# A change to a kernel

A Trainium2 kernel in raw Bass. Each change is traced through the code before it is run; then its result is given, and at the end why.

## The inputs

From the reference program:

~~~python
D_MODEL = 1024
BATCH = 1
SEQ = 512
DEPTH = 1
SB_HEADS = 8
SB_HEAD_DIM = 64
SB_WIDTH = SB_HEADS * SB_HEAD_DIM
SB_BLOCK = 128
POOL_WINDOWS = (2, 4, 8, 16)
POOL_GROUPS = 4
POOL_GROUP_DIM = 64
POOL_WIDTH = POOL_GROUPS * POOL_GROUP_DIM
GM_GROUPS = 4
GM_GROUP_DIM = 64
GM_WIDTH = GM_GROUPS * GM_GROUP_DIM
GM_CHUNK = 128
N_BRANCH = 3
D_FF = 4 * D_MODEL
RMS_EPS = 1e-6
IN_SIZES = (SB_WIDTH, SB_WIDTH, SB_WIDTH, POOL_WIDTH, GM_WIDTH, GM_WIDTH, N_BRANCH * D_MODEL)
D_IN = sum(IN_SIZES)
IN_SPLITS = tuple(int(s) for s in np.cumsum(IN_SIZES)[:-1])
GRID_W = 64
CTX_LEN = 256
N_MOD = 6
DIFF_HEADS = 4
DIFF_DH = 64
DIFF_VD = 2 * DIFF_DH
ATTN_WIDTH = DIFF_HEADS * DIFF_VD
HY_WIDTH = D_MODEL - ATTN_WIDTH
HY_ORDER = 2
HY_DIRS = 2
HY_EMB_DIM = 33
HY_BANDS = (HY_EMB_DIM - 1) // 2
HY_FILTER_ORDER = 64
HY_DECAY_TARGET = 1e-2
HY_FAST_DECAY_PCT = 0.3
HY_SLOW_DECAY_PCT = 1.5
Q_COLS = DIFF_HEADS * 2 * DIFF_DH
K_COLS = Q_COLS
V_COLS = ATTN_WIDTH
D_FF_2 = 2816
def setup_inputs(seed=0):
    out = dict(first_inputs(seed))
    for name, value in second_inputs(seed + 1).items():
        if name != "x":
            out[name + "_2"] = value
    return out
def setup_inputs(seed=0):
    import zlib
    import numpy as np
    out = dict(_drawn_inputs(seed))
    spreads = {}
    factors = {'gm_gain': 4.725,
     'b_spatial': 3.06,
     'ctx_2': 5.292,
     'c_ctx_2': 3.176,
     'b_mod_2': 7.126,
     'norm_mix_2': 8.0,
     'norm_ffn_2': 8.0,
     'lam_q1_2': 64.0,
     'lam_k1_2': 8.0,
     'lam_q2_2': 23.056,
     'lam_k2_2': 8.0,
     'subln_2': 40.313,
     'hy_conv_b_2': 43.025,
     'hy_b1_2': 3.642,
     'hy_b2_2': 2.741,
     'hy_freq_2': 8.0,
     'hy_norm_2': 39.978,
     'ffn_conv_b_2': 44.365,
     'final_norm_2': 2.799}
    for name, (base, spread) in spreads.items():
        noise = np.random.default_rng([zlib.crc32(name.encode()), seed]).standard_normal(out[name].shape)
        drawn = base * np.exp(spread * noise) if base else spread * noise
        out[name] = __import__('jax').numpy.asarray(drawn.astype(out[name].dtype))
    for name, factor in factors.items():
        out[name] = (out[name] * factor).astype(out[name].dtype)
    return out
~~~

## The kernel

This version passes the check below. Parts that the changes do not touch are left out, as marked.

~~~python
import numpy as np
import concourse.bass as bass
from concourse import mybir
from concourse.alu_op_type import AluOpType as ALU
from contextlib import ExitStack
F32 = mybir.dt.float32
F32R = mybir.dt.float32r
ACT = mybir.ActivationFunctionType
P = 128
S = 512
D = 1024
CHUNK = 2048
# ... lines 13 to 18 stand in the diff
MAGIC = 12582912.0
GATES = (8, 20)
# ... lines 21 to 25 left out
    def pack(blocks, kind="w"):
# ... lines 27 to 63 left out
    for hf in range(2):
# ... lines 65 to 109 left out
PLAN = plan()
UNITS, AT, MODS = [], {}, []
# ... lines 112 to 122 left out
NU = len(UNITS)
LAST_UNIT = {j: u for u, (j, _, _) in enumerate(UNITS)}
PRE = [u for u, (j, _, _) in enumerate(UNITS) if PLAN[j][0] == "pre"]
RAW_AT = {}
for _u in range(NU):
    for _i, _m in enumerate(MODS):
        if _m[2] == _u:
            for _h in range(2):
                RAW_AT["mod", _i, _h] = len(RAW_AT)
# ... lines 132 to 140 stand in the diff
class Waits:
    def __init__(self, engine, signal):
        self.engine, self.find, self.past = engine, signal, {}
    def wait_ge(self, name, n):
        s, before = self.find(name)
        if n > 0 and self.past.get(s.name, 0) < before + n:
            self.past[s.name] = before + n
            self.engine.wait_ge(s, before + n)
# ... lines 149 to 160 left out
BEFORE_IT = {f"{n}_{kind}": (kind, sum(k for _, k in names[:i]))
             for kind, names in SHARED.items() for i, (n, _) in enumerate(names)}
CHAINS = {"p_turn": (("p_n1", 8), ("p_n2", 8), ("p_n3", 8), ("p_n5", 4), ("p_n4", 8)),
# ... lines 164 to 170 stand in the diff
          "p_wide": (("p_o", 8), ("p_fo", 16), ("p_o2", 8), ("p_dn", 17)),
          "p_subn": (("p_sn", 4),),
          "high": (("qk_hi", 8), ("mx_hi", 4), ("ot_hi", 4), ("ef_hi", 4), ("g_hi", 12), ("ff_hi", 32), ("qk2_hi", 8),
                   ("ys_hi", 16), ("ug_hi", 22)),
# ... lines 175 to 182 stand in the diff
          "v_x": (("x2", 4), ("x1", 4), ("fin", 4)),
          "v_add": (("o2_xv", 2), ("dn_xv", 3)),
# ... lines 185 to 195 stand in the diff
BEFORE_IT.update({n: (kind, sum(k for _, k in names[:i]))
                  for kind, names in CHAINS.items() for i, (n, _) in enumerate(names)})
def lows(u):
    if u in PRE:
        return f"d_pre{u % SLOTS}", 32 * sum(1 for v in PRE if v <= u and v % SLOTS == u % SLOTS)
    n = sum(1 for v in POOL_LOW if v <= u)
    return ("lo_pool", n) if u in POOL_LOW else ("lo_dve", highs(u) - n)
def highs(u):
    return u + 1 - sum(1 for v in PRE if v <= u)
def mod_steps():
    out, n = [], 0
    for _, m, _ in MODS:
# ... lines 208 to 212 left out
def program(nc, a):
    ctx = ExitStack()
    with ctx:
        base = (nc.sbuf_base + 63) // 64 * 64
        names, sems, BANK = {}, {}, {}
        def at(name, kb, shape, dt=F32):
            names[name] = names.get(name, 0) + 1
            return nc.alloc_sbuf_tensor_at(f"{name}_{names[name]}", shape, dt, offset=base + int(kb * 1024))
# ... lines 221 to 225 left out
        def sem(name):
            return signal(name)[0]
# ... lines 228 to 232 left out
        HTh, HTl = at("HTh", 16, [P, 8, S], F32R), at("HTl", 32, [P, 8, S], F32R)
        TAB = [[at("tab", k, [P, 2, UNIT], F32R) for k in ks] for ks in ((128, 136), (32, 96))]
        RAW = [at("raw", 48 + 4 * i, [P, UNIT]) for i in range(RAWS)]
        WH = [at("wh", 64 + 4 * i, [P, UNIT], F32R) for i in range(SLOTS)]
        WL = [at("wl", 80 + 4 * i, [P, UNIT], F32R) for i in range(SLOTS)]
        FFh, FFl = at("FFh", 96, [P, 16, S], F32R), at("FFl", 128, [P, 16, S], F32R)
# ... lines 239 to 256 left out
        YS = [(at("ysh", k, [P, 2, S], F32R), at("ysl", k + 4, [P, 2, S], F32R)) for k in (0, 8, 168)]
# ... lines 258 to 263 stand in the diff
        TMP = at("TMP", 176, [P, 8, S])
# ... lines 265 to 270 left out
        SMT = at("small", 206.125, [P, 160])
# ... lines 272 to 274 left out
        PS = ctx.enter_context(nc.psum_tensor("PS", [P, 8, S], F32))
# ... lines 276 to 279 left out
        MOD, MODC, SILU = SMT[:, 0:48], SMT[:, 48:64], SMT[:, 64:80]
        AX, AC, AFF = SMT[:, 80:88], SMT[:, 88:96], SMT[:, 96:104]
        LAM, SUBG, LR, SUBR = SMT[:, 104:105], SMT[:, 105:106], SMT[:, 106:110], SMT[:, 110:158]
# ... lines 283 to 286 left out
        def T(k, n=S):
            return TMP[:, k, 0:n]
        def pp(name, i=0, n=1):
            return PPT[:, PP[name][0] + i:PP[name][0] + i + n]
        def f32(x):
            return x.bitcast(F32)
# ... lines 293 to 307 left out
        DIFF = [(h, qb) for h in range(4) for qb in range(4)]
# ... lines 309 to 311 left out
        CONV = ((0, slice(1, 256), slice(0, 255)), (2, slice(0, 255), slice(1, 256)),
# ... lines 313 to 334 left out
        def LOW_DONE(key, k):
# ... lines 336 to 341 stand in the diff
            return slice(256 * hf, 256 * hf + 256)
# ... lines 343 to 348 left out
        def tensor_program(engine):
# ... lines 350 to 352 left out
            at_unit = [-1]
            fresh = [False]
            turns = [tuple(range(8))]
            def bank(key, s, n, among=None):
                among = among or turns[0]
                i = place.get(among, -1) + 1
                place[among] = i
                b = among[i % len(among)]
                if drained[b] is not None:
                    e.wait_ge(drained[b][0], drained[b][1])
                drained[b] = (s, n)
                BANK[key] = b
                return b
            def mm(out, l, r, start, stop):
                return nc.tensor.matmul(out, l, r, start=start, stop=stop, skip_group_check=True)
            def used(i):
                if fresh[0]:
                    fresh[0] = False
                    i.then_inc(sem("w_used"), 1)
            def mm3(out, l, r, start, stop):
                used(mm(out, l[0], r[0], start, False))
                mm(out, l[0], r[1], False, False)
# ... lines 375 to 399 stand in the diff
                for j, k in enumerate(ks):
                    m = mm3(PS[:, b, :], weights(name, k * P, c, occ), xs(k), k == 0, k == ks[-1] and j == len(ks) - 1)
# ... lines 402 to 522 left out
                                m.then_inc(sem("p_sc"), 1)
# ... lines 524 to 773 left out
                r.then_inc(sem("p_ds"), 1)
# ... lines 775 to 916 left out
                            m.then_inc(sem("p_o2"), 1)
# ... lines 918 to 931 left out
                        m.then_inc(sem("p_n4"), 1)
# ... lines 933 to 944 left out
            def up_low(m, q):
                c, out = HALF(0), PS[:, BANK["up", m, q], HALF(0)]
                for k in KT:
                    _, w = (weights if (m, q, k) == (0, 0, 0) else held)("ffn_w_up_2", k * P, 2816 * q + m * P)
# ... lines 949 to 959 left out
            for m, q in FIRST:
                c = HALF(1)
                for k in KT:
                    e.wait_ge(*LOW_HALF(k, 1))
                    i = mm3(PS[:, BANK["up", m, q], c], weights("ffn_w_up_2", k * P, 2816 * q + m * P),
                            (HTh[:, k, c], HTl[:, k, c]), k == 0, k == 7)
# ... lines 966 to 973 stand in the diff
                            i = mm3(PS[:, b, :], weights("ffn_w_up_2", k * P, 2816 * q + m * P), HT(k), k == 0, k == 7)
                        i.then_inc(sem("p_up"), 1)
# ... lines 976 to 983 left out
        def scalar_program(engine):
            e = Waits(engine, signal)
# ... lines 986 to 999 stand in the diff
            def root(out, sums, dim, s, count):
                e.wait_ge(s, count)
# ... lines 1002 to 1018 left out
            def first(k):
                if k < 4:
                    weights(unit("w_in", 0, 1536 + k * P) + SLOTS - 1)
                    e.wait_ge("p_proj", k + 1)
                    ps = PS[:, BANK["proj", k], :]
# ... lines 1024 to 1039 left out
                        **({"scale": 0.125} if j < 4 else {})).then_inc(sem("qk_hi"), 1)
# ... lines 1041 to 1047 left out
                    act(T((4, 5, 4)[k]), T(3), ACT.Sin).then_inc(sem("f_sin"), 1)
# ... lines 1049 to 1289 left out
                act(dh, T(2 + r % 3), ACT.Copy, **({"scale": 0.125} if r < 4 else {})).then_inc(sem("qk2_hi"), 1)
# ... lines 1291 to 1301 left out
                    engine.dma_start(a["xs"].rearrange("(t p) d -> p t d", p=P), X[:, :, :]).then_inc(sem("d_xs"), 16)
# ... lines 1303 to 1338 left out
                    accum_out=ND[n % 4][:, 2 + m:3 + m]).then_inc(sem("df_e"), 1)
# ... lines 1340 to 1398 left out
            for o in range(2):
                for f in range(4):
                    weights(unit("dft_f", 128, f * P, o) + SLOTS - 1)
                    if f == 0 and o == 0:
                        e.wait_ge("sub_v", 4)
                        act(SUBR[:, 16:32], SUBR[:, 16:32], ACT.Sqrt, scale=2.0 ** -8,
                            bias=1e-6 * 2.0 ** -8).then_inc(sem("sub_rt"), 1)
# ... lines 1406 to 1440 left out
            engine.dma_start(X[:, :, :], a["xs"].rearrange("(t p) d -> p t d", p=P)).then_inc(sem("d_xb"), 16)
# ... lines 1442 to 1446 left out
            for k in range(4):
                e.wait_ge("p_n5", k + 1)
                act(O3h[:, k, :], PS[:, BANK["n5", k], :], ACT.Copy, scale=pp("hy_norm_2", k)).then_inc(sem("n5_hi"), 1)
# ... lines 1450 to 1455 left out
            def shifted_half(hf):
# ... lines 1457 to 1469 stand in the diff
                    if k == 3 and hf == 0:
# ... lines 1471 to 1479 left out
            for i in range(4):
# ... lines 1481 to 1484 left out
                else:
# ... lines 1486 to 1509 stand in the diff
                            for c, s in ((0, 7), (1, 12)):
                                cols = slice(256 * c, 256 * c + 256)
# ... lines 1512 to 1517 left out
                            act(half(Y, 3, 0), half(Y, 3, 0), ACT.Copy, scale=NL[:, 23:24]).then_inc(sem("fin_a"), 1)
# ... lines 1519 to 1526 left out
        def vector_program(engine):
            e = Waits(engine, signal)
            tt, ts, stt = nc.vector.tensor_tensor, nc.vector.tensor_scalar, nc.vector.scalar_tensor_tensor
            low, summed = [0], [0]
            def modulation(i, h):
                _, m, _ = MODS[i]
                j, c = RAW_AT["mod", i, h], 2 * m + h
                r = RAW[j % RAWS][:, :]
                e.wait_ge(f"d_raw{j % RAWS}", 16 * (j // RAWS + 1))
                e.wait_ge("d_sc", 16)
                if m < 8:
# ... lines 1538 to 1540 left out
                    e.wait_ge("mod_acc", MOD_STEPS[i] - 4 + 2 * h)
                    stt(TMP[:, 6:8, :].rearrange("p a n -> p (a n)"), r, 1.0, BC[0][:, :], ALU.mult, ALU.mult,
# ... lines 1543 to 1558 stand in the diff
                    low[0] += 1
            for i in range(4):
# ... lines 1561 to 1563 left out
                ts(Y[:, i, :], X[:, i, :], N1[:, 12 + i:13 + i], None, ALU.mult).then_inc(sem("n1_xn"), 1)
            e.wait_ge("d_c", 16)
            for k in KT:
                e.wait_ge("n1_hi", k + 1)
                stt(HTl[:, k, :], PS[:, BANK["n1", k], :], pp("g_mix_pre", k), f32(HTh[:, k, :]), ALU.mult,
                    ALU.subtract).then_inc(sem("n1_lo"), 1)
# ... lines 1570 to 1585 left out
            def filter_layer(l):
                ps, y, n = PS[:, BANK["filt", l], :], T(3), T((4, 5, 4)[l])
# ... lines 1588 to 1651 left out
                stt(x, z, 0.0, x, ALU.max, ALU.add).then_inc(sem("sb_sp"), 1)
# ... lines 1653 to 1655 left out
                nc.vector.tensor_copy(SPH[h % 2][:, o], x).then_inc(sem("sb_ph"), 1)
# ... lines 1657 to 1947 left out
                    nc.vector.reduce_max(r[:, m:m + 1], s, axis=mybir.AxisListType.X, negate=True).then_inc(sem("df_mx"), 1)
# ... lines 1949 to 1952 left out
                nc.vector.reciprocal(q, r[:, 2:4]).then_inc(sem("df_r"), 1)
                e.wait_ge("df_r", 2 * n + 1)
                e.wait_ge("lam_v", 5)
                ts(r[:, 4:5], r[:, 2:3], q[:, 1:2], LAM, ALU.mult, ALU.mult).then_inc(sem("df_r"), 1)
# ... lines 1957 to 2056 left out
            def out_2(i, n):
                q = 4 * n + i
                x = half(X, i, n)
                e.wait_ge("p_o2", q + 1)
# ... lines 2061 to 2068 left out
            def shifted_half(hf):
                c = HALF(hf)
                def close(k):
# ... lines 2072 to 2085 stand in the diff
                    if k == 3 and hf == 0:
                        total(N4, 2, "n4_v", "o2_sq")
                for k in (6, 7):
                    close(k)
            def scaled_n4(i):
                factor(N4, i, "n4_v", "n4_rt")
                ts(XN4[:, i, :], X[:, i, :], N4[:, 20 + i:21 + i], None, ALU.mult).then_inc(sem("n4_xn"), 1)
# ... lines 2093 to 2112 left out
            def last_tile():
# ... lines 2114 to 2116 left out
                for c in range(2):
                    cols, wide = slice(256 * c, 256 * c + 256), slice(S + 256 * c, S + 256 * c + 256)
                    e.wait_ge("p_dn", 16 + c)
# ... lines 2120 to 2129 left out
                e.wait_ge("nl_rt", 4)
                nc.vector.reciprocal(NL[:, 23:24], NL[:, 19:20]).then_inc(sem("nl_v"), 1)
# ... lines 2132 to 2152 stand in the diff
                        x = half(X, i, n)
                        if c == 15:
                            last_tile()
                            continue
                        e.wait_ge("p_dn", c + 1)
# ... lines 2158 to 2170 left out
        def gpsimd_program(engine):
            e = Waits(engine, signal)
# ... lines 2173 to 2185 stand in the diff
            def load_pre(u):
                k, i = u % SLOTS, PRE.index(u)
                e.wait_ge("w_used", u - SLOTS + 1)
                engine.dma_start(WH[k][:, :], a["wd"][i, 0]).then_inc(sem(f"d_pre{k}"), 16)
                engine.dma_start(WL[k][:, :], a["wd"][i, 1]).then_inc(sem(f"d_pre{k}"), 16)
# ... lines 2191 to 2206 left out
            nc.gpsimd.memset(DEC[0:1, :].rearrange("p (o d c) -> p o d c", o=2, d=2)[:, :, 1, :], 0.0).then_inc(sem("dec0"), 1)
# ... lines 2208 to 2215 left out
                    tt(T(k), T(3), T(5), op).then_inc(sem("tap_ed"), 1)
# ... lines 2217 to 2220 left out
                tt(dst[pr, j, sh:], src[pr, j, sh:], src[pr, j, :S - sh], ALU.add).then_inc(sem("pg"), 1)
                e.wait_ge("pg", grown[0] + 1)
                nc.gpsimd.tensor_copy(dst[pr, j, 0:sh], src[pr, j, 0:sh]).then_inc(sem("pg"), 1)
# ... lines 2224 to 2235 left out
                tt(src[pr, j, 0:16], src[pr, j, 0:16], cnt[pr, j, :], ALU.mult).then_inc(sem("pg"), 1)
# ... lines 2237 to 2239 left out
                                    fill=0.0, base=0, channel_multiplier=-1).then_inc(sem("pg"), 1)
# ... lines 2241 to 2252 left out
                tt(z, z, GU[:, j, :], ALU.mult).then_inc(sem("mx_gu"), 1)
# ... lines 2254 to 2264 left out
                tt(BC[m][:, S:], EG[3 * m + 1], EG[3 * m + 2], ALU.add).then_inc(sem("eg_add"), 1)
# ... lines 2266 to 2268 left out
                tt(x[0], x[0], x[1], ALU.add).then_inc(sem("g_add"), 1)
                e.wait_ge("g_mul", 3 * q + 3)
                e.wait_ge("g_add", 2 * q + 1)
                tt(x[0], x[0], x[2], ALU.add).then_inc(sem("g_add"), 1)
# ... lines 2273 to 2335 left out
            for hf in range(2):
# ... lines 2337 to 2349 stand in the diff
                    e.wait_ge("n4_xn", 4)
# ... lines 2351 to 2353 left out
        def sync_program(engine):
            e = Waits(engine, signal)
            loaded = [0]
            def load():
                n = loaded[0]
                kind, x, h = LOADS[n]
                if n >= RAWS:
# ... lines 2361 to 2368 stand in the diff
                    order, odd, _ = PLAN[j][1][0][0]
                    for k in (0, 1, 6, 7):
                        e.wait_ge(f"d_tap{k}", 64)
                    engine.dma_start(RAW[r][:, :].rearrange("p (t c) -> p t c", t=2),
                                     a["taps"][order, odd, :, o // S:o // S + 2, :]).then_inc(sem(f"d_raw{r}"), 16)
                else:
                    engine.dma_start(RAW[r][:, :w], a["ws"][j, :, o:o + w]).then_inc(sem(f"d_raw{r}"), 16)
                loaded[0] += 1
            def weights(upto):
                while loaded[0] < len(LOADS):
                    kind, x, _ = LOADS[loaded[0] - RAWS]
                    if (x if kind == "unit" else MODS[x][2]) > upto:
                        return
                    load()
# ... lines 2383 to 2385 left out
            engine.dma_start(PPT[:, :], a["pp"]).then_inc(sem("d_c"), 16)
# ... lines 2387 to 2516 left out
    tl = np.linspace(0.0, 1.0, L, dtype=np.float32)
# ... lines 2518 to 2546 left out
    at = np.arange(256)
# ... lines 2548 to 2551 left out
def kernel(**inputs):
# ... lines 2553 to 2563 left out
    for j, (kind, blocks) in enumerate(chunks):
# ... lines 2565 to 2574 left out
        at = 0
# ... lines 2576 to 2607 left out
    args = {k: nc.dram_tensor("in_" + k, list(v.shape), F32, kind="ExternalInput").ap() for k, v in arrays.items()}
    args["out"] = nc.dram_tensor("out", [S, D], F32, kind="ExternalOutput").ap()
    args["kd"] = nc.dram_tensor("kd", [2, 4, P, 2, S], F32, kind="Internal").ap()
    args["taps"] = nc.dram_tensor("taps", [2, 2, P, 4, S], F32, kind="Internal").ap()
# ... lines 2612 to 2614 left out
    args["xs"] = nc.dram_tensor("xs", [S, D], F32, kind="Internal").ap()
# ... lines 2616 to 2619 left out
~~~

## The check

Each version is built for the chip and then run in the instruction-level simulator with its race detector on. The run must end, and the outputs must be finite and agree with the reference within bounds. A version can fail by a data race, a semaphore race, a deadlock, NaN or inf, wrong values, a read of memory that it has not written, or a refusal by the build. The simulator fills memory that was never written with NaN and refuses most reads of bytes that still belong to an earlier tile.

## Change 1, to the kernel above

~~~diff
--- before.py
+++ after.py
@@ -13,6 +13,9 @@
 UNIT = 1024
 SLOTS = 4
 RAWS = 4
+HALFSLOT = 512
+SEVEN = range(3, 22)
+LEAD = 5
 EARLY = 2
 AHEAD = 8
 BEFORE = 8
@@ -132,9 +135,64 @@
     if _u not in PRE:
         RAW_AT["unit", _u, 0] = len(RAW_AT)
 LOADS = list(RAW_AT)
-POOL_LOW = [u for u in range(NU) if u not in PRE and (
-    u < 2 or AT["w_in_2", 0, 1536][0][0] + SLOTS - 1 <= u < AT["w_out_2", 0, 0][0][0] + SLOTS - 1
-    or any(u == AT[x][0][0] for x in (((0, 1, 2), 0, 0), ((1, 1, 2), 0, 0), ("w_ff_in", 0, 0))))]
+RUNS = (range(3, 12), range(12, 22))
+PAIR = {m: tuple(AT["ffn_w_up_2", 0, o + m * P][0][0] for o in (0, 2816)) for m in SEVEN}
+PAIR_OF = {u: (m, x) for m, us in PAIR.items() for x, u in enumerate(us)}
+def uses():
+    out = []
+    for u in range(NU):
+        if u not in PAIR_OF:
+            out.append(("unit", u))
+            continue
+        m, x = PAIR_OF[u]
+        if x:
+            continue
+        run = RUNS[m in RUNS[1]]
+        out.append(("A11", m))
+        if m > run[0]:
+            out += [("S4", m - 1), ("A22", m - 1)]
+        out += [(n, m) for n in ("S2", "A12", "S1", "S3")]
+        if m == run[-1]:
+            out += [("S4", m), ("A22", m)]
+    return out
+USES = uses()
+NUSE = len(USES)
+USE = {x: j for j, x in enumerate(USES)}
+def places():
+    at, out, last, free = 0, [], {}, []
+    for j, (kind, _) in enumerate(USES):
+        n = 2 if kind == "unit" else 1
+        at += at % n
+        out.append((at // 2 % SLOTS, at % 2 * HALFSLOT))
+        free.append(max(last.get((at + i) % (2 * SLOTS), -1) for i in range(n)) + 1)
+        for i in range(n):
+            last[(at + i) % (2 * SLOTS)] = j
+        at += n
+    return out, free
+PLACE, FREE = places()
+def ahead(j):
+    i = j
+    while i + 1 < NUSE and i + 1 <= j + LEAD and FREE[i + 1] <= j:
+        i += 1
+    return i
+def ahead_of(u):
+    return ahead(USE["unit", u])
+def sums():
+    out = []
+    for run in RUNS:
+        out += [(n, run[0]) for n in ("S1", "S3", "S2")]
+        for m in run:
+            out.append(("S4", m))
+            if m + 1 in run:
+                out += [(n, m + 1) for n in ("S1", "S3", "S2")]
+    return out
+SUMS = sums()
+def summed_at(n, m):
+    return "w_sum", SUMS.index((n, m)) + 1
+POOL_LOW = [j for j in range(NUSE) if j not in PRE and (
+    j < 2 or AT["w_in_2", 0, 1536][0][0] + SLOTS - 1 <= j < AT["w_out_2", 0, 0][0][0] + SLOTS - 1
+    or any(j == AT[x][0][0] for x in (((0, 1, 2), 0, 0), ((1, 1, 2), 0, 0), ("w_ff_in", 0, 0)))
+    or USES[j][0] == "A22")]
 KT = range(8)
 def unit(name, r, c, occ=0):
     return AT[name, r, c][occ][0]
@@ -164,7 +222,7 @@
           "p_first": (("p_proj", 4), ("p_gmv", 4), ("p_qk", 8), ("p_v", 4)),
           "p_side": (("p_filt", 3), ("p_tap", 16), ("p_mix", 4)),
           "p_early": (("p_eg", 6), ("p_eb", 4), ("p_ef", 2)),
-          "p_score": (("p_sc", 24), ("p_ds", 16)),
+          "p_score": (("p_sc", 24), ("p_ds", 16), ("p_part", 76)),
           "p_weight": (("p_lk", 24), ("p_dt", 16)),
           "p_value": (("p_val", 24), ("p_dv", 16)),
           "p_narrow": (("p_ff", 32), ("p_up", 44)),
@@ -175,8 +233,8 @@
           "low": (("qk_lo", 8), ("mx_lo", 4), ("ot_lo", 4), ("g_lo", 12), ("qk2_lo", 8)),
           "v_side": (("f_red", 21), ("tap_mul", 16), ("pg_pool", 4), ("gm_nv", 4), ("mx_z", 2)),
           "v_gate": (("eg_raw", 6), ("eg_mul", 4), ("ef_v", 8), ("g_mul", 18)),
-          "v_score": (("sb_sp", 24), ("df_mx", 32)),
-          "v_split": (("sb_ph", 24), ("df_r", 32)),
+          "v_score": (("sb_sp", 24), ("df_mx", 32), ("part_v", 76)),
+          "v_split": (("sb_ph", 24), ("df_r", 32), ("t_lo", 4)),
           "v_weight": (("sb_pl", 24), ("df_w", 16)),
           "v_narrow": (("ff_sq", 32), ("uc_v", 154), ("fin_y", 3)),
           "v_wide": (("o_y", 8), ("fo_y", 16), ("o2_v", 8), ("dn_v", 17)),
@@ -185,11 +243,11 @@
           "v_sub": (("sub_v", 7), ("o2_lo", 4)),
           "a_first": (("proj_ev", 4), ("gmv_ev", 4), ("v_ev", 4), ("fo_c", 8)),
           "a_sig": (("eg_sig", 6), ("g_sig", 18)),
-          "a_filt": (("f_sin", 3), ("dec", 4)),
+          "a_filt": (("f_sin", 3), ("dec", 4), ("part_cp", 38)),
           "a_narrow": (("ff_relu", 32), ("up_a", 22), ("fin_a", 1)),
-          "a_exp": (("sb_e2", 24), ("df_e", 32)),
-          "g_side": (("dec0", 1), ("tap_ed", 16), ("pg", 17), ("mx_gu", 2)),
-          "g_sum": (("eg_add", 2), ("g_add", 12)),
+          "a_exp": (("sb_e2", 24), ("df_e", 32), ("t_hi", 4)),
+          "g_side": (("dec0", 1), ("tap_ed", 16), ("pg", 17), ("mx_gu", 2), ("t_sum", 4)),
+          "g_sum": (("eg_add", 2), ("g_add", 12), ("w_sum", 76)),
           "g_wide": (("o2_xp", 6), ("dn_xp", 14)),
           "p_qk2": (("p_q2", 4), ("p_kx", 4)),
           "low_pool": (("ff_lo", 32), ("ys_lo", 16), ("ug_lo", 22))}
@@ -258,6 +316,12 @@
         O3h, O3l = at("O3h", 152, [P, 4, S], F32R), at("O3l", 160, [P, 4, S], F32R)
         XN3, XN4 = at("xn3", 168, [P, 4, S]), at("xn4", 96, [P, 4, D])
         Y = at("Y", 160, [P, 4, D])
+        Z4 = at("z4", 112, [P, 8, S])
+        TF = [at("tf", 136 + 4 * i, [P, 4, 256]) for i in range(4)]
+        TH = [(at("th", k, [P, 4, 256], F32R), at("tl", k + 4, [P, 4, 256], F32R)) for k in (152, 160, 168, 120)]
+        S1W = at("s1w", 200, [P, HALFSLOT])
+        P1C = [at("p1c", 202 + i, [P, 256]) for i in range(2)]
+        P5C = at("p5c", 204, [P, 256])
         V1 = at("V1", 160, [P, 4, S])
         W4 = at("w4", 168, [P, D])
         NEG = at("neg", 202, [P, 2, P], F32R)
@@ -336,6 +400,29 @@
             return key + ("_lp" if k % 4 == 1 else "_lo"), NORM_LOW(k)
         def LOW_HALF(k, hf):
             return ("n4_lp", 2 * hf + k // 4 + 1) if k % 4 == 1 else ("n4_lo", 6 * hf + k + 1 - (k + 2) // 4)
+        def source(n, m):
+            a, b = (RAW[RAW_AT["unit", u, 0] % RAWS] for u in PAIR[m])
+            return {"A11": a[:, 0:HALFSLOT], "A12": a[:, HALFSLOT:], "A22": b[:, HALFSLOT:], "S1": S1W[:, :],
+                    "S2": a[:, 0:HALFSLOT], "S3": b[:, 0:HALFSLOT], "S4": a[:, HALFSLOT:]}[n]
+        def raw_ready(u):
+            i = RAW_AT["unit", u, 0]
+            return f"d_raw{i % RAWS}", 16 * (i // RAWS + 1)
+        def slot(j):
+            k, o = PLACE[j]
+            n = UNITS[USES[j][1]][2] if USES[j][0] == "unit" else HALFSLOT
+            return WH[k][:, o:o + n], WL[k][:, o:o + n]
+        def at_step(m, i):
+            n, back = (("A11", 0), ("S4", 1), ("A22", 1), ("S2", 0), ("A12", 0), ("S1", 0), ("S3", 0))[i]
+            if back and m - 1 not in RUNS[m in RUNS[1]]:
+                return USE["A11", m]
+            return USE[n, m - back]
+        def PART(m, i):
+            return "p_part", 4 * (m - SEVEN[0]) + i + 1
+        def COPIED(m, i):
+            return "part_cp", 2 * (m - SEVEN[0]) + i + 1
+        def ADDED(m, i):
+            return "part_v", 4 * (m - SEVEN[0]) + i + 1
+        LEFT_HALF, RIGHT_HALF = slice(0, 256), slice(256, 512)
         def Z_HALF(k, hf):
             return "n4_za" if k % 4 > 1 else "n4_zv", 4 * hf + 2 * (k // 4) + k % 2 + 1
         def HALF(hf):
@@ -375,25 +462,30 @@
                 return mm(out, l[1], r[0], False, stop)
             def tp(out, in_):
                 return nc.tensor.transpose(out, in_, IDENT)
+            def begin(j):
+                if j != at_unit[0]:
+                    assert j == at_unit[0] + 1
+                    at_unit[0] = j
+                    fresh[0] = j > 0
+                    s, n_low = lows(j)
+                    e.wait_ge(s, n_low)
             def weights(name, r, c, occ=0):
                 u, o, n = AT[name, r, c][occ]
-                if u != at_unit[0]:
-                    assert u == at_unit[0] + 1
-                    at_unit[0] = u
-                    fresh[0] = u > 0
-                    s, n_low = lows(u)
-                    e.wait_ge(s, n_low)
-                k = u % SLOTS
+                j = USE["unit", u]
+                begin(j)
+                k = PLACE[j][0]
                 return WH[k][:, o:o + n], WL[k][:, o:o + n]
             def held(name, r, c):
                 u, o, n = AT[name, r, c][0]
-                e.wait_ge(*lows(u))
-                k = u % SLOTS
+                j = USE["unit", u]
+                e.wait_ge(*lows(j))
+                k = PLACE[j][0]
                 return WH[k][:, o:o + n], WL[k][:, o:o + n]
             def high(name, r, c):
                 u, o, n = AT[name, r, c][0]
-                e.wait_ge("w_hi", highs(u))
-                return WH[u % SLOTS][:, o:o + n]
+                j = USE["unit", u]
+                e.wait_ge("w_hi", highs(j))
+                return WH[PLACE[j][0]][:, o:o + n]
             def tile(h, l, k):
                 return h[:, k, :], l[:, k, :]
             def group(b, name, c, xs, ks, occ=0):
@@ -966,8 +1058,49 @@
                 i.then_inc(sem("p_up"), 1)
             early_banks = tuple(BANK["up", m, q] for m, q in FIRST)
             turns[0] = tuple(x for x in range(8) if x not in early_banks) + early_banks
+            def product(n, m, out, xs, start):
+                begin(USE[n, m])
+                h, l = slot(USE[n, m])
+                for k in range(4):
+                    c = slice(k * P, (k + 1) * P)
+                    i = mm3(out, (h[:, c], l[:, c]), xs(k), start and k == 0, k == 3)
+                return i
+            def quarter(k0, c):
+                return lambda k: (HTh[:, k0 + k, c], HTl[:, k0 + k, c])
+            def turned(i):
+                def xs(k):
+                    e.wait_ge("t_lo", i + 1)
+                    return TH[i][0][:, k, :], TH[i][1][:, k, :]
+                return xs
+            def up_bank(m, q, c):
+                return PS[:, BANK["up", m, q], c]
+            def seven_first(m):
+                for q in range(2):
+                    bank(("up", m, q), "uc_v", 7 * m + 6 + q)
+                product("A11", m, up_bank(m, 0, LEFT_HALF), quarter(0, HALF(0)), True).then_inc(sem("p_part"), 1)
+            def seven_rest(m):
+                product("S2", m, up_bank(m, 1, RIGHT_HALF), turned(1), True).then_inc(sem("p_part"), 1)
+                e.wait_ge(*COPIED(m, 0))
+                product("A12", m, up_bank(m, 0, LEFT_HALF), quarter(4, HALF(0)), False)
+                product("S1", m, up_bank(m, 0, RIGHT_HALF), turned(0), True).then_inc(sem("p_part"), 1)
+                e.wait_ge(*ADDED(m, 0))
+                product("S3", m, up_bank(m, 1, LEFT_HALF), turned(2), True).then_inc(sem("p_part"), 1)
+            def seven_last(m):
+                e.wait_ge(*ADDED(m, 1))
+                product("S4", m, up_bank(m, 0, RIGHT_HALF), quarter(4, HALF(1)), False).then_inc(sem("p_up"), 1)
+                e.wait_ge(*ADDED(m, 3))
+                product("A22", m, up_bank(m, 1, LEFT_HALF), turned(3), False).then_inc(sem("p_up"), 1)
             for first_m, count in ((0, 12), (12, 10)):
+                run = RUNS[first_m > 0]
                 for m in range(first_m, first_m + count):
+                    if m in run:
+                        seven_first(m)
+                        if m > run[0]:
+                            seven_last(m - 1)
+                        seven_rest(m)
+                        if m == run[-1]:
+                            seven_last(m)
+                        continue
                     for q in range(2 if m > 1 else 0):
                         b = bank(("up", m, q), "uc_v", 7 * m + (6 if q == 0 else 7))
                         for k in KT:
@@ -986,14 +1119,21 @@
             act = nc.scalar.activation
             done = [0]
             def weights(upto):
-                while done[0] <= min(upto, NU - 1):
-                    u = done[0]
-                    if u not in PRE:
+                while done[0] <= min(upto, NUSE - 1):
+                    j = done[0]
+                    kind, u = USES[j]
+                    if kind != "unit":
+                        if kind[0] == "A":
+                            e.wait_ge(*raw_ready(PAIR[u][kind == "A22"]))
+                        else:
+                            e.wait_ge(*summed_at(kind, u))
+                        e.wait_ge("w_used", FREE[j])
+                        act(slot(j)[0], source(kind, u), ACT.Copy).then_inc(sem("w_hi"), 1)
+                    elif u not in PRE:
                         i, n = RAW_AT["unit", u, 0], UNITS[u][2]
-                        e.wait_ge(f"d_raw{i % RAWS}", 16 * (i // RAWS + 1))
-                        if u >= SLOTS:
-                            e.wait_ge("w_used", u - SLOTS + 1)
-                        act(WH[u % SLOTS][:, :n], RAW[i % RAWS][:, :n], ACT.Copy).then_inc(sem("w_hi"), 1)
+                        e.wait_ge(*raw_ready(u))
+                        e.wait_ge("w_used", FREE[j])
+                        act(slot(j)[0], RAW[i % RAWS][:, :n], ACT.Copy).then_inc(sem("w_hi"), 1)
                     done[0] += 1
             def tables(name):
                 nc.scalar.preload_act_table_set(name)
@@ -1457,13 +1597,11 @@
                 c = HALF(hf)
                 def close(k):
                     e.wait_ge(*Z_HALF(k, hf))
-                    act(HTh[:, k, c], T(4 + k % 4)[:, c], ACT.Copy).then_inc(sem("n4_hi"), 1)
+                    act(HTh[:, k, c], Z4[:, k, c], ACT.Copy).then_inc(sem("n4_hi"), 1)
                 for k in KT:
                     if k % 4 > 1:
                         e.wait_ge("p_n4", 4 * hf + k // 2 + 1)
-                        if k >= 4:
-                            e.wait_ge(*LOW_HALF(k - 4, hf))
-                        act(T(4 + k % 4)[:, c], PS[:, BANK["n4", hf, k // 2], HALF(k % 2)], ACT.Identity,
+                        act(Z4[:, k, c], PS[:, BANK["n4", hf, k // 2], HALF(k % 2)], ACT.Identity,
                             scale=AFF[:, k:k + 1], bias=MOD[:, 24 + k:25 + k]).then_inc(sem("n4_za"), 1)
                     if k > 1:
                         close(k - 2)
@@ -1486,24 +1624,70 @@
                     root(N4[:, 16 + i:17 + i], N4[:, 8 + i:9 + i], D, "n4_v", 2 * i + 1).then_inc(sem("n4_rt"), 1)
             weights(u + SLOTS + 3)
             shifted_half(1)
+            def centre(m):
+                e.wait_ge("p_up", 2 * m + 1)
+                e.wait_ge("ug_lo", m - 3)
+                act(T(m % 4), PS[:, BANK["up", m, 0], :], ACT.Identity, scale=pp("ffn_conv_w_2", 22 + m),
+                    bias=pp("ffn_conv_b_2", m)).then_inc(sem("up_a"), 1)
+            def gelu(m):
+                e.wait_ge("uc_v", 7 * m + 6)
+                act(T(m % 4), T(m % 4), ACT.Gelu).then_inc(sem("up_g"), 1)
+            def gated_high(m, first_m):
+                e.wait_ge("uc_v", 7 * m + 7)
+                if first_m:
+                    e.wait_ge("p_dn", 8)
+                act(FFh[:, m - first_m, :], T(m % 4), ACT.Copy).then_inc(sem("ug_hi"), 1)
+            def turned_high(i):
+                e.wait_ge("t_sum", 4 if i == 3 else i + 1)
+                e.wait_ge("p_o2", 8)
+                if i == 3:
+                    e.wait_ge("n4_lo", 12)
+                    e.wait_ge("n4_lp", 4)
+                act(TH[i][0][:, :, :], TF[i][:, :, :], ACT.Copy).then_inc(sem("t_hi"), 1)
+            def kept(m, i):
+                e.wait_ge(*PART(m, 2 * i))
+                if i == 0:
+                    act(P1C[m % 2][:, :], PS[:, BANK["up", m, 0], LEFT_HALF], ACT.Copy).then_inc(sem("part_cp"), 1)
+                else:
+                    if m > SEVEN[0]:
+                        e.wait_ge(*ADDED(m - 1, 3))
+                    act(P5C[:, :], PS[:, BANK["up", m, 0], RIGHT_HALF], ACT.Copy).then_inc(sem("part_cp"), 1)
             for first_m, count in ((0, 12), (12, 10)):
-                for m in range(first_m, first_m + count):
-                    weights(unit("ffn_w_up_2", 0, 2816 + m * P) + SLOTS - 1)
-                    e.wait_ge("p_up", 2 * m + 1)
-                    e.wait_ge("ug_lo", m - 3)
-                    z = T(m % 4)
-                    act(z, PS[:, BANK["up", m, 0], :], ACT.Identity, scale=pp("ffn_conv_w_2", 22 + m),
-                        bias=pp("ffn_conv_b_2", m)).then_inc(sem("up_a"), 1)
-                    e.wait_ge("uc_v", 7 * m + 6)
-                    act(z, z, ACT.Gelu).then_inc(sem("up_g"), 1)
-                    e.wait_ge("uc_v", 7 * m + 7)
-                    if first_m:
-                        e.wait_ge("p_dn", 8)
-                    act(FFh[:, m - first_m, :], z, ACT.Copy).then_inc(sem("ug_hi"), 1)
+                run = RUNS[first_m > 0]
+                for m in range(first_m, run[0]):
+                    weights(ahead_of(unit("ffn_w_up_2", 0, 2816 + m * P)))
+                    centre(m)
+                    gelu(m)
+                    gated_high(m, first_m)
+                    if m < 2:
+                        for i in (2 * m, 2 * m + 1):
+                            turned_high(i)
+                for m in run:
+                    back = m > run[0]
+                    weights(ahead(at_step(m, 0)))
+                    kept(m, 0)
+                    weights(ahead(at_step(m, 1)))
+                    if back:
+                        centre(m - 1)
+                    weights(ahead(at_step(m, 3)))
+                    if back:
+                        gelu(m - 1)
+                    weights(ahead(at_step(m, 4)))
+                    kept(m, 1)
+                    weights(ahead(at_step(m, 5)))
+                    if back:
+                        gated_high(m - 1, first_m)
+                    weights(ahead(at_step(m, 6)))
+                m = run[-1]
+                weights(ahead(USE["S4", m]))
+                centre(m)
+                weights(ahead(USE["A22", m]))
+                gelu(m)
+                gated_high(m, first_m)
                 if first_m:
                     tables("sqrt_and_others")
                 for n in range(2):
-                    weights(unit("ffn_w_down_2", (first_m + count - 1) * P, n * S) + SLOTS - 1)
+                    weights(ahead_of(unit("ffn_w_down_2", (first_m + count - 1) * P, n * S)))
                     for i in range(4 if first_m else 0):
                         q = 4 * n + i
                         if q == 7:
@@ -1543,16 +1727,20 @@
                         accum_out=MODC[:, c:c + 1]).then_inc(sem("mod_acc"), 1)
                 stt(r, r, 1.0, SC[:, :], ALU.mult, ALU.mult, accum_out=MOD[:, c:c + 1]).then_inc(sem("mod_acc"), 1)
             def weights(upto):
-                while low[0] <= min(upto, NU - 1):
+                while low[0] <= min(upto, NUSE - 1):
                     u = low[0]
                     begun = summed[0] < len(MODS) and MODS[summed[0]][2] == u
                     if begun:
                         modulation(summed[0], 0)
                     if u not in POOL_LOW and u not in PRE:
-                        n, k = UNITS[u][2], u % SLOTS
+                        h, l = slot(u)
+                        kind, x = USES[u]
                         e.wait_ge("w_hi", highs(u))
-                        tt(WL[k][:, :n], RAW[RAW_AT["unit", u, 0] % RAWS][:, :n], f32(WH[k][:, :n]),
-                           ALU.subtract).then_inc(sem("lo_dve"), 1)
+                        if kind == "unit":
+                            tt(l, RAW[RAW_AT["unit", x, 0] % RAWS][:, :UNITS[x][2]], f32(h),
+                               ALU.subtract).then_inc(sem("lo_dve"), 1)
+                        else:
+                            tt(l, source(kind, x), f32(h), ALU.subtract).then_inc(sem("lo_dve"), 1)
                     if begun:
                         modulation(summed[0], 1)
                         summed[0] += 1
@@ -2072,14 +2260,12 @@
                     if k % 4 == 1:
                         return
                     e.wait_ge("n4_hi", 8 * hf + k + 1)
-                    tt(HTl[:, k, c], T(4 + k % 4)[:, c], f32(HTh[:, k, c]), ALU.subtract).then_inc(sem("n4_lo"), 1)
+                    tt(HTl[:, k, c], Z4[:, k, c], f32(HTh[:, k, c]), ALU.subtract).then_inc(sem("n4_lo"), 1)
                 for k in KT:
                     if k % 4 < 2:
                         e.wait_ge("p_n4", 4 * hf + k // 2 + 1)
                         e.wait_ge("ax", 3)
-                        if k >= 4:
-                            e.wait_ge(*LOW_HALF(k - 4, hf))
-                        ts(T(4 + k % 4)[:, c], PS[:, BANK["n4", hf, k // 2], HALF(k % 2)], AFF[:, k:k + 1],
+                        ts(Z4[:, k, c], PS[:, BANK["n4", hf, k // 2], HALF(k % 2)], AFF[:, k:k + 1],
                            MOD[:, 24 + k:25 + k], ALU.mult, ALU.add).then_inc(sem("n4_zv"), 1)
                     if k > 1:
                         close(k - 2)
@@ -2132,21 +2318,69 @@
                 e.wait_ge("nl_v", 9)
                 e.wait_ge("fin_y", 3)
                 ts(y[:, S:], y[:, S:], NL[:, 23:24], None, ALU.mult).then_inc(sem("fin"), 1)
+            def up_conv(m):
+                z, ps = T(m % 4), PS[:, BANK["up", m, 0], :]
+                e.wait_ge("up_a", m + 1)
+                for i, (w, do, di) in enumerate(CONV):
+                    e.wait_ge("uc_v", 7 * m + i)
+                    stt(z[:, do], ps[:, di], pp("ffn_conv_w_2", 22 * w + m), z[:, do], ALU.mult,
+                        ALU.add).then_inc(sem("uc_v"), 1)
+            def up_gate(m):
+                e.wait_ge("up_g", m + 1)
+                e.wait_ge("p_up", 2 * m + 2)
+                tt(T(m % 4), T(m % 4), PS[:, BANK["up", m, 1], :], ALU.mult).then_inc(sem("uc_v"), 1)
+            def turned_low(i):
+                e.wait_ge("t_hi", i + 1)
+                tt(TH[i][1][:, :, :], TF[i][:, :, :], f32(TH[i][0][:, :, :]), ALU.subtract).then_inc(sem("t_lo"), 1)
+            def first_sum(m):
+                v = P1C[m % 2][:, :]
+                e.wait_ge(*COPIED(m, 0))
+                e.wait_ge(*PART(m, 1))
+                tt(v, PS[:, BANK["up", m, 1], RIGHT_HALF], v, ALU.add).then_inc(sem("part_v"), 1)
+            def second_sum(m):
+                x, v = PS[:, BANK["up", m, 0], RIGHT_HALF], P1C[m % 2][:, :]
+                e.wait_ge(*COPIED(m, 1))
+                e.wait_ge(*ADDED(m, 0))
+                tt(x, x, v, ALU.add).then_inc(sem("part_v"), 1)
+            def last_sums(m):
+                x, y = PS[:, BANK["up", m, 1], LEFT_HALF], PS[:, BANK["up", m, 1], RIGHT_HALF]
+                e.wait_ge(*PART(m, 3))
+                tt(x, x, P1C[m % 2][:, :], ALU.add).then_inc(sem("part_v"), 1)
+                e.wait_ge(*ADDED(m, 2))
+                tt(y, x, P5C[:, :], ALU.add).then_inc(sem("part_v"), 1)
             for first_m, count in ((0, 12), (12, 10)):
-                for m in range(first_m, first_m + count):
-                    z, ps = T(m % 4), PS[:, BANK["up", m, 0], :]
-                    weights(unit("ffn_w_up_2", 0, m * P) + SLOTS - 1)
-                    e.wait_ge("up_a", m + 1)
-                    for i, (w, do, di) in enumerate(CONV):
-                        e.wait_ge("uc_v", 7 * m + i)
-                        stt(z[:, do], ps[:, di], pp("ffn_conv_w_2", 22 * w + m), z[:, do], ALU.mult,
-                            ALU.add).then_inc(sem("uc_v"), 1)
-                    weights(unit("ffn_w_up_2", 0, 2816 + m * P) + SLOTS - 1)
-                    e.wait_ge("up_g", m + 1)
-                    e.wait_ge("p_up", 2 * m + 2)
-                    tt(z, z, PS[:, BANK["up", m, 1], :], ALU.mult).then_inc(sem("uc_v"), 1)
+                run = RUNS[first_m > 0]
+                for m in range(first_m, run[0]):
+                    weights(ahead_of(unit("ffn_w_up_2", 0, m * P)))
+                    up_conv(m)
+                    weights(ahead_of(unit("ffn_w_up_2", 0, 2816 + m * P)))
+                    up_gate(m)
+                    if m in (1, 2):
+                        for i in (2 * m - 2, 2 * m - 1):
+                            turned_low(i)
+                for m in run:
+                    back = m > run[0]
+                    if back:
+                        last_sums(m - 1)
+                    weights(ahead(at_step(m, 0)))
+                    weights(ahead(at_step(m, 1)))
+                    if back:
+                        up_conv(m - 1)
+                    weights(ahead(at_step(m, 3)))
+                    first_sum(m)
+                    weights(ahead(at_step(m, 4)))
+                    if back:
+                        up_gate(m - 1)
+                    weights(ahead(at_step(m, 5)))
+                    second_sum(m)
+                m = run[-1]
+                last_sums(m)
+                weights(ahead(USE["S4", m]))
+                up_conv(m)
+                weights(ahead(USE["A22", m]))
+                up_gate(m)
                 for n in range(2):
-                    weights(unit("ffn_w_down_2", (first_m + count - 1) * P, n * S) + SLOTS - 1)
+                    weights(ahead_of(unit("ffn_w_down_2", (first_m + count - 1) * P, n * S)))
                     for i in range(4):
                         q = 4 * n + i
                         c = (8 if first_m else 0) + q
@@ -2173,13 +2407,17 @@
             tt = nc.gpsimd.tensor_tensor
             low = [0]
             def weights(upto):
-                while low[0] <= min(upto, NU - 1):
+                while low[0] <= min(upto, NUSE - 1):
                     u = low[0]
                     if u in POOL_LOW:
-                        n, k = UNITS[u][2], u % SLOTS
+                        h, l = slot(u)
+                        kind, x = USES[u]
                         e.wait_ge("w_hi", highs(u))
-                        tt(WL[k][:, :n], RAW[RAW_AT["unit", u, 0] % RAWS][:, :n], f32(WH[k][:, :n]),
-                           ALU.subtract).then_inc(sem("lo_pool"), 1)
+                        if kind == "unit":
+                            tt(l, RAW[RAW_AT["unit", x, 0] % RAWS][:, :UNITS[x][2]], f32(h),
+                               ALU.subtract).then_inc(sem("lo_pool"), 1)
+                        else:
+                            tt(l, source(kind, x), f32(h), ALU.subtract).then_inc(sem("lo_pool"), 1)
                     if u in PRE:
                         load_pre(u)
                     low[0] += 1
@@ -2337,13 +2575,67 @@
                 for k in (1, 5):
                     c = HALF(hf)
                     e.wait_ge("n4_hi", 8 * hf + k + 1)
-                    tt(HTl[:, k, c], T(5)[:, c], f32(HTh[:, k, c]), ALU.subtract).then_inc(sem("n4_lp"), 1)
+                    tt(HTl[:, k, c], Z4[:, k, c], f32(HTh[:, k, c]), ALU.subtract).then_inc(sem("n4_lp"), 1)
                     weights(unit("ffn_w_up_2", 0, 0))
+            def gated_low(m, first_m):
+                e.wait_ge("ug_hi", m + 1)
+                if m == 4:
+                    e.wait_ge("t_lo", 4)
+                tt(FFl[:, m - first_m, :], T(m % 4), f32(FFh[:, m - first_m, :]), ALU.subtract).then_inc(sem("ug_lo"), 1)
+            def shared_sums():
+                b11, b12 = Z4[:, 0:4, HALF(0)], Z4[:, 0:4, HALF(1)]
+                b21, b22 = Z4[:, 4:8, HALF(0)], Z4[:, 4:8, HALF(1)]
+                t1, t2, t3, t4 = (x[:, :, :] for x in TF)
+                e.wait_ge("p_o2", 8)
+                e.wait_ge("n4_zv", 8)
+                e.wait_ge("n4_za", 8)
+                tt(t1, b12, b11, ALU.subtract).then_inc(sem("t_sum"), 1)
+                e.wait_ge("t_sum", 1)
+                tt(t2, b22, t1, ALU.subtract).then_inc(sem("t_sum"), 1)
+                tt(t3, b22, b12, ALU.subtract).then_inc(sem("t_sum"), 1)
+                e.wait_ge("t_sum", 2)
+                tt(t4, b21, t2, ALU.subtract).then_inc(sem("t_sum"), 1)
+            def weight_s1_s3(m):
+                s1, s3 = source("S1", m), source("S3", m)
+                e.wait_ge(*raw_ready(PAIR[m][1]))
+                if m > SEVEN[0]:
+                    e.wait_ge(*lows(USE["S1", m - 1]))
+                    e.wait_ge(*summed_at("S2", m - 1))
+                else:
+                    e.wait_ge("p_n4", 8)
+                tt(s1, s3, source("A22", m), ALU.add).then_inc(sem("w_sum"), 1)
+                e.wait_ge(*raw_ready(PAIR[m][0]))
+                e.wait_ge(*summed_at("S1", m))
+                tt(s3, source("A11", m), s3, ALU.subtract).then_inc(sem("w_sum"), 1)
+            def weight_s2(m):
+                e.wait_ge(*lows(USE["A11", m]))
+                e.wait_ge(*summed_at("S3", m))
+                tt(source("S2", m), source("S1", m), source("A11", m), ALU.subtract).then_inc(sem("w_sum"), 1)
+            def weight_s4(m):
+                e.wait_ge(*lows(USE["A12", m]))
+                e.wait_ge(*summed_at("S2", m))
+                tt(source("S4", m), source("A12", m), source("S2", m), ALU.subtract).then_inc(sem("w_sum"), 1)
             for first_m, count in ((0, 12), (12, 10)):
-                for m in range(first_m, first_m + count):
-                    e.wait_ge("ug_hi", m + 1)
-                    tt(FFl[:, m - first_m, :], T(m % 4), f32(FFh[:, m - first_m, :]), ALU.subtract).then_inc(sem("ug_lo"), 1)
+                run = RUNS[first_m > 0]
+                if first_m == 0:
+                    shared_sums()
+                    gated_low(0, 0)
+                    weight_s1_s3(run[0])
+                    weight_s2(run[0])
+                for m in run:
+                    weight_s4(m)
+                    if m - 2 >= first_m:
+                        gated_low(m - 2, first_m)
+                    if m + 1 in run:
+                        weight_s1_s3(m + 1)
+                        weight_s2(m + 1)
+                    weights(USE["A22", m])
+                for m in run[-2:]:
+                    gated_low(m, first_m)
                 for q in range(6 if first_m else 8):
+                    if first_m == 0 and q == 4:
+                        weight_s1_s3(RUNS[1][0])
+                        weight_s2(RUNS[1][0])
                     x = half(X, q % 4, q // 4)
                     c = (8 if first_m else 0) + q
                     e.wait_ge("dn_v", c + 1)
@@ -2361,8 +2653,12 @@
                     was, y, g = LOADS[n - RAWS]
                     if was == "mod":
                         e.wait_ge("mod_acc", MOD_STEPS[y] - (1 - g) * (2 if MODS[y][1] < 8 else 1))
+                    elif y in PAIR_OF:
+                        m, b = PAIR_OF[y]
+                        for op in (("S3", "A22") if b else ("S4",)):
+                            e.wait_ge(*lows(USE[op, m]))
                     else:
-                        e.wait_ge(*lows(y))
+                        e.wait_ge(*lows(USE["unit", y]))
                 j, o, w = (MODS[x][0], h * UNIT, UNIT) if kind == "mod" else UNITS[x]
                 r = n % RAWS
                 if PLAN[j][0] == "taps":
~~~

### Trace

1. The hunks, in order.
- Constants: `HALFSLOT`, `SEVEN = range(3, 22)`, `LEAD = 5`.
- `uses`, `places`, `ahead`, `sums`, `POOL_LOW`: the weight order is now by use j rather than unit u. A pair of up units becomes seven half-slot uses.
- Chains: new counts `p_part`, `part_v`, `t_lo`, `t_hi`, `t_sum`, `part_cp`, `w_sum`.
- Buffers: `Z4` 112–128 KiB, `TF` 136–152, `TH` 152–176 and 120–128, `S1W` 200, `P1C` 202 and 203, `P5C` 204.
- Helpers `source`, `slot`, `at_step`, `PART`, `COPIED`, `ADDED`.
- Tensor: `begin`, `product`, `seven_first/rest/last` on banks `("up", m, q)`.
- Scalar: `weights` by use, `Z4` in the n4 step, `centre`, `gelu`, `turned_high`, `kept`, and a new loop order.
- Vector: lows by use, `up_conv`, `up_gate`, `turned_low`, the sums.
- GpSimd: lows by use, `shared_sums`, `weight_s1_s3`, `weight_s2`, `weight_s4`, delayed `gated_low`.
- Sync: reload waits for raw slots that held a pair.

2. Algebra. S1 = A21+A22, S3 = A11−A21, S2 = S1−A11, S4 = A12−S2. t1 = B12−B11, t2 = B22−t1, t3 = B22−B12, t4 = B21−t2. The up-0 bank gets P1+P2 on the left and P5+U2+P3 on the right. The up-1 bank gets U3−P4 on the left (t4 carries the sign) and U3+P5 on the right. This is Winograd's seven-product form, and it is right.

3. PSUM bits. Does `S1` with start on the right half spoil the left half of the same bank? The Trainium skill's PSUM page says a `first_mm` clears the bits of the whole 2 KiB bank, but not its data. A12 has already accumulated on the left by then, and nothing is added there afterwards. In up 1, S3's start clears the right half's bits, and only Vector writes that half later. S4 and A22 add onto columns whose bits S1 and S3 set last, and Vector writes leave those bits alone. Closed.

4. Bank overlap. `kept(m, 0)` reads up 0 after `PART(m, 0)`, and A12 waits for `COPIED(m, 0)`. `first_sum` reads up 1 before S3, which waits for `ADDED(m, 0)`. `second_sum` follows `COPIED(m, 1)`, and S4 waits for `ADDED(m, 1)`. A22 waits for `ADDED(m, 3)`. Each Vector sum has one PSUM input, which the same page permits. Closed.

5. `P1C[m % 2]` is rewritten by `kept(m, 0)`, which waits only for A11(m). Is the read in `last_sums(m-2)` ordered before it? On TensorE, A22(m-2) waits for `ADDED(m-2, 3)` and precedes A11(m). The skill states that matmuls complete in program order, so this closes.

6. Memory. `FFl` row 4 starts at 128+8 = 136 KiB, on `TF[0]`. `if m == 4: e.wait_ge("t_lo", 4)` covers it. `TH[3]` lies on `Z4[:, 4:8]`. `turned_high(3)` waits for `t_sum` 4, `n4_lo` 12 and `n4_lp` 4, which are all the other engines' reads. `TH[1:3]` shares 160–176 with `Y` and `W4`. Part of their use is in left-out lines, so that stays undecided.

7. Slots. Before pair 3 every use is a unit of two half slots, so `PLACE` is j % 4 and `FREE[j] = j - 3`, the old `u - SLOTS + 1`. Call the up units of m = 0, 1, 2 U00, U01, U10, U11, U20, U21, with U00 = j0. Then U10 = j0+2, U11 = j0+3, U21 = j0+5. For m = 3 = `run[0]`, `uses()` gives A11 = j0+6, S2 = j0+7, A12 = j0+8, S1 = j0+9, S3 = j0+10.
A11 and S2 are the two halves of the slot that U10 held, so `FREE` is j0+3 for both. A12 takes U11's slot, so its `FREE` is j0+4.

8. First trips of the scalar loop. m = 0: `ahead(U01)`, j = j0+1, reaches j0+4 (`FREE` j0+1). It stops before j0+5 (`FREE` j0+2). `centre(0)`, `gelu(0)`, `gated_high(0, 0)` and `turned_high` 0 and 1 follow.
m = 1: `weights(ahead_of(unit("ffn_w_up_2", 0, 2816 + m * P)))` with j = j0+3. U20 and U21 pass. A11(3) has `FREE` j0+3 <= j0+3 and passes. S2(3) is j0+7 <= j+5 with `FREE` j0+3, and passes. A12(3) has `FREE` j0+4 and stops. So this call must also issue S2(3), and it stands in front of `centre(1)`.
For S2 the scalar code runs `e.wait_ge(*summed_at(kind, u))`. `SUMS` begins S1(3), S3(3), S2(3), so this waits for `w_sum` 3.

9. Who gives `w_sum` 3? GpSimd does: `shared_sums()`, `gated_low(0, 0)` (`ug_hi` 1, given at scalar m = 0), `weight_s1_s3(3)` for counts 1 and 2, then `weight_s2(3)`. The last begins `e.wait_ge(*lows(USE["A11", m]))`, because S2 overwrites A11's raw half. A11 is not in `POOL_LOW`: the added clause takes only `A22`, and the other clauses name earlier units. So it waits for Vector's `lo_dve` for use j0+6.

10. Does Vector issue that low before it needs scalar? m = 0: `ahead(U00)` reaches j0+3, and `ahead(U01)` reaches j0+4. m = 1: `ahead(U10)`, j = j0+2, reaches j0+5 (`FREE` j0+2). A11(3) has `FREE` j0+3 > j0+2, so the call stops short of it. Next comes `up_conv(1)`, whose first line is `e.wait_ge("up_a", m + 1)`, that is 2. The call that would issue A11(3)'s low, `ahead(U11)`, stands after `up_conv(1)`.

11. `up_a` reaches 2 only through `centre(1)`, which scalar issues after step 8's call. The cycle: scalar waits in S2(3) for `w_sum` 3. GpSimd waits in `weight_s2(3)` for A11(3)'s low. Vector waits in `up_conv(1)` for `up_a` 2, which scalar has not yet issued. All three queues are in order, so none can pass its wait.

12. Could something earlier break it? An earlier Vector `weights` call reaching j0+6 would do so, and lines 2093–2112 are left out. That call would need `w_hi` for A11(3), which waits for `w_used` j0+3, the first counted matmul of U11. The visible Vector calls around it climb only from j0+3 upward. Scalar's `weights(u + SLOTS + 3)` before `shifted_half(1)` has `u` in left-out lines. If it reached S2(3), scalar would only stop sooner. Nothing printed breaks the cycle.

13. The steady loop, briefly. In pair m, scalar's step at S3(m-1) needs S2(m), whose A11(m) low is within Vector's `ahead(S1(m-1))`, before any wait on that scalar step. At m = 12, Vector issues A11's low in the same `weights` call, before S2's. Only the entry to the first run closes a circle.

14. Weighing. The algebra, PSUM bits, banks and printed buffer waits hold. `Y`/`W4` against `TH` is open. The three-engine wait at m = 1 is fixed by program order on every schedule and is met before the first seven-product. The forecast is a hang.

Verdict before the run: it deadlocks (chance of passing: 7 in 100).

### Result

The version deadlocked.

~~~text
DeadlockException: Deadlock detected!
simulate(): machine quiescent with 34 timeline(s) still parked — deadlock:
  core 0 I-10406: parked on SemWait { wait: SyncWait { sync_type: semaphore, id: 190, ant_name: Some("s_g_sum"), wait_mode: sem_ge_imm, wait_value: Some(17), wait_reg: None }, receive_overhead_ns: 8 }
  core 0 I-13005: parked on SemWait { wait: SyncWait { sync_type: semaphore, id: 196, ant_name: Some("s_a_narrow"), wait_mode: sem_ge_imm, wait_value: Some(34), wait_reg: None }, receive_overhead_ns: 11 }
  core 0 I-14410: parked on SemWait { wait: SyncWait { sync_type: semaphore, id: 112, ant_name: Some("s_lo_dve"), wait_mode: sem_ge_imm, wait_value: Some(152), wait_reg: None }, receive_overhead_ns: 8 }
  core 0 I-15296: parked on SemWait { wait: SyncWait { sync_type: semaphore, id: 112, ant_name: Some("s_lo_dve"), wait_mode: sem_ge_imm, wait_value: Some(158), wait_reg: None }, receive_overhead_ns: 0 }
  core 0 I-6238: parked on SemWait { wait: SyncWait { sync_type: semaphore, id: 112, ant_name: Some("s_lo_dve"), wait_mode: sem_ge_imm, wait_value: Some(152), wait_reg: None }, receive_overhead_ns: 29 }
[cut]
~~~

## Trying a fix

Steps 8 to 11 found it. `s_g_sum` 17 is `w_sum` 3 (14 before it), `s_a_narrow` 34 is `up_a` 2 (32 before it), and `s_lo_dve` 152 fits the low of A11(3). The message is cut. Scalar must issue `centre(1)` before it waits in S2(3).

~~~diff
--- before.py
+++ after.py
@@ -1656,6 +1656,7 @@
                 run = RUNS[first_m > 0]
                 for m in range(first_m, run[0]):
+                    weights(ahead_of(unit("ffn_w_up_2", 0, m * P)))
+                    centre(m)
                     weights(ahead_of(unit("ffn_w_up_2", 0, 2816 + m * P)))
-                    centre(m)
                     gelu(m)
                     gated_high(m, first_m)
~~~

Scalar now follows Vector's order. At m = 1 its first call ends at j0+5, `centre(1)` frees `up_conv(1)`, and Vector reaches A11(3)'s low, so `weight_s2(3)` can give `w_sum` 3. The entry at m = 3 and the second run close no new circle on recount. No count, wait or buffer changes. The open risk is the use of 160 to 176 and 200 to 205 KiB in left-out lines, which the deadlock may have hidden. Chance of passing: 77 in 100.

The patched version passed the check.

The pass confirms that the circle is broken and that the left-out buffer uses hold in the simulator; the patched version was not run on a chip. The patch cures the fault by order alone. It gives up issuing some highs before the `centre` of the same trip; at m = 1 these are A11(3) and S2(3). "Scalar must issue `centre(1)` before it waits in S2(3)" is too strong: Vector issuing A11(3)'s low before `up_conv(1)` would also open the circle.

## Why change 1 failed

The rule is from the code and the message: on in-order queues, a wait whose increment depends on an instruction behind that same wait never passes. Before the change, Scalar's high copies waited only for loaded raw data and a free slot, so running ahead of `up_a` was harmless. S2(3) added an input computed by GpSimd. A chip would hang too; the Trainium skill's page on debugging hangs lists unsatisfiable semaphore waits.

The trace in hindsight. Steps 8 to 11 decided it, and they hold.

Step 13 is false in "scalar's step at S3(m-1) needs S2(m)": S2(m) is four uses after S3(m-1) and five after S1(m-1). With `LEAD = 5`, Scalar's call at S1(m-1) already reaches it. Its conclusion stands, since Vector's call at A12(m-1) already includes A11(m).

Step 12 leaned on left-out lines; the first result settles that no earlier Vector call issued A11(3)'s low. Step 6's `Y`/`W4` doubt is settled in the simulator only: the patched version leaves those buffers as they are and passes.

To carry over. Where a prefetch loop is extended to items computed by another engine, list what each call issues at the entry to the new region, and check that no call waits on an engine that needs, directly or through further engines, work standing later in the caller's own queue.
